# Short convolution moved to token-major layout with shifted copies by DMA, one transpose of the gated product, and a rescheduled set of modulation sums

A Trainium2 kernel in raw Bass, reviewed for correctness before it was run.

## The reference

~~~python
import math
import jax, jax.numpy as jnp
from jax import lax
import numpy as np
D_MODEL = 2048
BATCH = 1
SEQ = 256
DEPTH = 2
EXPAND = 2
W_MIX = EXPAND * D_MODEL
W_CONV = W_MIX // 2
CONV_GROUPS = 16
CONV_WIDTH = 3
N_RET_HEADS = 8
W_RET = W_MIX - W_CONV
RET_DV = W_RET // N_RET_HEADS
RET_DK = RET_DV // 2
W_QK = N_RET_HEADS * RET_DK
RET_CHUNK = 128
ROPE_THETA = 10000.0
NORM_EPS = 1e-6
W_IN_SPLITS = (W_CONV, W_CONV, W_CONV, W_CONV, W_QK, W_QK, W_RET, W_RET)
W_IN_TOTAL = sum(W_IN_SPLITS)
kernel_name = "hybrid_shortconv_retention_parallel_heads"
def _rmsnorm(x, gain):
    xf = x.astype(jnp.float32)
    y = xf * lax.rsqrt(jnp.mean(xf * xf, axis=-1, keepdims=True) + NORM_EPS)
    return (y * gain.astype(jnp.float32)).astype(x.dtype)
def _rope(t, positions):
    half = t.shape[-1] // 2
    inv_freq = ROPE_THETA ** (-jnp.arange(half, dtype=jnp.float32) / half)
    ang = positions.astype(jnp.float32)[..., None] * inv_freq
    cos, sin = jnp.cos(ang)[:, :, None, :], jnp.sin(ang)[:, :, None, :]
    tf = t.astype(jnp.float32)
    t1, t2 = tf[..., :half], tf[..., half:]
    return jnp.concatenate([t1 * cos - t2 * sin, t1 * sin + t2 * cos], axis=-1)
def _causal_short_conv(u, w):
    s = u.shape[1]
    up = jnp.pad(u, ((0, 0), (CONV_WIDTH - 1, 0), (0, 0)))
    return sum(w[k] * up[:, k:k + s] for k in range(CONV_WIDTH))
def _retention_chunkwise(q, k, v):
    b, s, h, dk = q.shape
    dv = v.shape[-1]
    n = s // RET_CHUNK
    log_gamma = jnp.log(1.0 - 2.0 ** (-5.0 - jnp.arange(h, dtype=jnp.float32)))
    idx = jnp.arange(RET_CHUNK, dtype=jnp.float32)
    diff = idx[:, None] - idx[None, :]
    decay_in = jnp.where(diff[None] >= 0,
                         jnp.exp(jnp.maximum(diff, 0.0)[None] * log_gamma[:, None, None]), 0.0)
    zeta = jnp.exp((RET_CHUNK - 1 - idx)[:, None] * log_gamma[None])
    xi = jnp.exp((idx + 1.0)[:, None] * log_gamma[None])
    gamma_chunk = jnp.exp(RET_CHUNK * log_gamma)
    qc = q.reshape(b, n, RET_CHUNK, h, dk)
    kc = k.reshape(b, n, RET_CHUNK, h, dk)
    vc = v.reshape(b, n, RET_CHUNK, h, dv)
    scores = jnp.einsum('bnihd,bnjhd->bnhij', qc, kc) * decay_in[None, None]
    inner = jnp.einsum('bnhij,bnjhe->bnihe', scores, vc)
    kv = jnp.einsum('bnjhd,bnjhe->bnhde', kc * zeta[None, None, :, :, None], vc)
    def step(state, kv_i):
        return gamma_chunk[None, :, None, None] * state + kv_i, state
    _, states_prev = lax.scan(step, jnp.zeros((b, h, dk, dv), jnp.float32), jnp.moveaxis(kv, 1, 0))
    states_prev = jnp.moveaxis(states_prev, 0, 1)
    cross = jnp.einsum('bnihd,bnhde->bnihe', qc, states_prev) * xi[None, None, :, :, None]
    return (inner + cross).reshape(b, s, h, dv)
def _head_groupnorm(y, gain):
    mu = jnp.mean(y, axis=-1, keepdims=True)
    var = jnp.mean(jnp.square(y - mu), axis=-1, keepdims=True)
    yn = (y - mu) * lax.rsqrt(var + NORM_EPS)
    return yn.reshape(y.shape[0], y.shape[1], -1) * gain.astype(jnp.float32)
def _mixer_layer(x, c, positions, norm_pre, norm_post, w_ada, b_ada, w_in, conv_w, gn_gain, w_out):
    b, s, _ = x.shape
    mod = jax.nn.silu(c) @ w_ada + b_ada
    shift, scale, gate = jnp.split(mod, 3, axis=-1)
    h = _rmsnorm(x, norm_pre) * (1.0 + scale[:, None, :]) + shift[:, None, :]
    z = h @ w_in
    offs = list(np.cumsum(W_IN_SPLITS)[:-1])
    gb, gcin, u, g_c, q, k, v, g_r = jnp.split(z, offs, axis=-1)
    y_conv = gb * _causal_short_conv(gcin * u, conv_w)
    y_conv = y_conv * jax.nn.silu(g_c)
    q = _rope(q.reshape(b, s, N_RET_HEADS, RET_DK), positions)
    k = _rope(k.reshape(b, s, N_RET_HEADS, RET_DK), positions) * (RET_DK ** -0.5)
    v = v.reshape(b, s, N_RET_HEADS, RET_DV).astype(jnp.float32)
    ret = _head_groupnorm(_retention_chunkwise(q, k, v), gn_gain).astype(x.dtype)
    y_ret = ret * jax.nn.silu(g_r)
    o = jnp.concatenate([y_conv, y_ret], axis=-1) @ w_out
    return x + gate[:, None, :] * _rmsnorm(o, norm_post)
def setup_inputs(seed: int = 0) -> dict:
    key = jax.random.key(seed)
    ks = jax.random.split(key, 12)
    f32 = jnp.float32
    x = jax.random.normal(ks[0], (BATCH, SEQ, D_MODEL), f32)
    c = jax.random.normal(ks[1], (BATCH, D_MODEL), f32)
    offset = jax.random.randint(ks[2], (BATCH, 1), 0, 1024, dtype=jnp.int32)
    positions = jnp.arange(SEQ, dtype=jnp.int32)[None, :] + offset
    norm_pre = 1.0 + 0.05 * jax.random.normal(ks[3], (DEPTH, D_MODEL), f32)
    norm_post = 1.0 + 0.05 * jax.random.normal(ks[4], (DEPTH, D_MODEL), f32)
    w_ada = 0.1 * D_MODEL ** -0.5 * jax.random.normal(ks[5], (DEPTH, D_MODEL, 3 * D_MODEL), f32)
    b_ada = 0.01 * jax.random.normal(ks[6], (DEPTH, 3 * D_MODEL), f32)
    w_in = D_MODEL ** -0.5 * jax.random.normal(ks[7], (DEPTH, D_MODEL, W_IN_TOTAL), f32)
    conv_w = CONV_WIDTH ** -0.5 * jax.random.normal(ks[8], (DEPTH, CONV_WIDTH, W_CONV), f32)
    gn_gain = 1.0 + 0.05 * jax.random.normal(ks[9], (DEPTH, W_RET), f32)
    w_out = W_MIX ** -0.5 * jax.random.normal(ks[10], (DEPTH, W_MIX, D_MODEL), f32)
    return {"x": x, "c": c, "positions": positions, "norm_pre": norm_pre, "norm_post": norm_post,
            "w_ada": w_ada, "b_ada": b_ada, "w_in": w_in, "conv_w": conv_w,
            "gn_gain": gn_gain, "w_out": w_out}
def reference(x, c, positions, norm_pre, norm_post, w_ada, b_ada, w_in, conv_w, gn_gain, w_out):
    for l in range(DEPTH):
        x = _mixer_layer(x, c, positions, norm_pre[l], norm_post[l], w_ada[l], b_ada[l],
                         w_in[l], conv_w[l], gn_gain[l], w_out[l])
    return x
_drawn_inputs = setup_inputs
def setup_inputs(seed=0):
    import zlib
    import numpy as np
    out = dict(_drawn_inputs(seed))
    spreads = {}
    factors = {'norm_pre': 6.423, 'norm_post': 8.0, 'b_ada': 3.971, 'gn_gain': 200.0}
    for name, (base, spread) in spreads.items():
        noise = np.random.default_rng([zlib.crc32(name.encode()), seed]).standard_normal(out[name].shape)
        drawn = base * np.exp(spread * noise) if base else spread * noise
        out[name] = __import__('jax').numpy.asarray(drawn.astype(out[name].dtype))
    for name, factor in factors.items():
        out[name] = (out[name] * factor).astype(out[name].dtype)
    return out
~~~

## The kernel before

This version passed the check below.

Parts that the change does not touch are left out, as marked.

~~~python
import math
from collections import namedtuple
from contextlib import ExitStack
from itertools import chain
import numpy as np
import concourse.bass as bass
from concourse import mybir
F32 = mybir.dt.float32
F32R = mybir.dt.float32r
I32 = mybir.dt.int32
ALU = mybir.AluOpType
ACT = mybir.ActivationFunctionType
P = 128
D = 2048
S = 256
LAYERS = 2
KT = D // P
NT = S // P
W_CONV = 2048
HEADS = 8
DK, DV = 128, 256
HALF = DK // 2
W_QK = HEADS * DK
CONV_K = 3
EPS = 1e-6
COL_GB, COL_GC, COL_U, COL_G = 0, W_CONV, 2 * W_CONV, 3 * W_CONV
COL_Q = 4 * W_CONV
COL_V = COL_Q + 2 * W_QK
COL_GR = COL_V + HEADS * DV
BLK = 512
TILES = BLK // P
CK = 4
GROUPS = KT // CK
TURNS = 4
NB = D // BLK
OUT_CH = 2 * D // (CK * P)
SLOTS = 4
RING = 4
COL = 32
QK, VV, GR, GC, UU, GG, GB = range(7)
BLOCKS = 7
BLOCK_COL = {VV: COL_V, GR: COL_GR, GC: COL_GC, UU: COL_U, GG: COL_G, GB: COL_GB}
OUT_ORDER = (0, 1, 2, 4, 5, 6, 7, 3)
PRM_B, PRM_PRE, PRM_GN, PRM_C, PRM_CW = 0, 96, 128, 160, 176
PRM = 272
FRONT_GROUPS = ((0, 2), (2, 2), (4, 4), (8, 4), (12, 4))
LAST_GROUP = len(FRONT_GROUPS) - 1
# ... lines 48 to 65 left out
CH = chunk_table()
AT_IN = {(c.l, c.j, c.b, c.g): n for n, c in enumerate(CH) if not c.out}
AT_OUT = {(c.l, c.j, c.g): n for n, c in enumerate(CH) if c.out}
FRONT = len(FRONT_GROUPS) * BLOCKS
HALVES = [sum(c.halves for c in CH[:n]) for n in range(len(CH) + 1)]
SPILL = 2
NEXT = AT_IN[1, 0, 0, 0]
BY_TILES = [(AT_OUT[l, NB - 1, OUT_CH - 2], AT_OUT[l, NB - 1, OUT_CH - 1]) for l in range(LAYERS)] + [(NEXT, NEXT + 1)]
IN_RING = [(n, h) for n, c in enumerate(CH) if n != NEXT for h in range(c.halves)]
RING_NO = {nh: u for u, nh in enumerate(IN_RING)}
UNITS = [(0, g, half, None) for g in range(GROUPS) for half in range(2)]
UNITS += [(1, g, None, i) for i in range(NT) for g in range(2)]
UNITS += [(1, g, half, None) for g in range(2, GROUPS) for half in range(2)]
UNIT = {u: k for k, u in enumerate(UNITS)}
COLUMNS = [(0, g, None) for g in range(len(FRONT_GROUPS))]
COLUMNS += [(1, g, i) for i in range(NT) for g in range(3)] + [(1, 3, None)]
COLUMN = {u: k for k, u in enumerate(COLUMNS)}
COLUMN[1, 2, None] = COLUMN[1, 2, NT - 1]
FRONT_AFTER = [1, 1, 1, 1, 1, 1, 1] + [2, 1, 1, 1, 1, 1, 1] + [2, 1, 1, 1, 1, 1, 1] + [2, 1, 1, 1, 0, 0, 0]
FRONT_AFTER += [0] * BLOCKS
FRONT_CHUNKS = [(2 * g + part, kc) for g, (_, tiles) in enumerate(FRONT_GROUPS) for part in range(2)
                for kc in range(tiles)]
FRONT_FIRST = 2 * FRONT_GROUPS[0][1]
FRONT_BLOCKS = 2 * len(FRONT_GROUPS)
FRONT_VECTOR = {0: (), 1: (), 2: (), 3: (), 4: (1, 3), 5: (1,), 6: (3,)}
FRONT_LATE = 2 * BLOCKS
FRONT_ROW = {2: 2, 4: 3, 8: 4, 11: 5, 15: 6, 18: 7, 22: 8, 25: 9}
FRONT_SUM = {2: 2, 4: 3, 8: 4, 11: 5, 16: 6, 18: 7, 23: 8, 25: 9}
FRONT_MOD = {3: 2, 6: 3, 10: 4, 13: 5, 18: 6, 20: 7, 25: 8, 27: 9}
Steps_at = namedtuple("Steps_at", "rope radd trq qkt v scores p inner stats sgr yn mult tr yrhi yrlo"
                      " gcopy cu trc y0 conv sg gate trg ymul yhi ylo")
USUAL = Steps_at(rope=5, radd=6, trq=6, qkt=8, v=9, scores=7, p=9, inner=9, stats=11, sgr=13, yn=13, mult=14,
                 tr=14, yrhi=16, yrlo=17, gcopy=17, cu=21, trc=21, y0=23, conv=24, sg=25, gate=29, trg=29,
                 ymul=31, yhi=32, ylo=33)
FIRST = Steps_at(rope=2, radd=3, trq=4, qkt=6, v=3, scores=6, p=8, inner=9, stats=11, sgr=7, yn=13, mult=13,
                 tr=17, yrhi=19, yrlo=20, gcopy=99, cu=8, trc=9, y0=11, conv=12, sg=9, gate=10, trg=21,
                 ymul=23, yhi=24, ylo=25)
ALL_TURNS = LAYERS * TURNS
def base(t):
    return AT_IN[0, 0, 0, LAST_GROUP] if t == 0 else AT_IN[t // TURNS, t % TURNS, 0, 0]
def steps(t):
    return FIRST if t == 0 else USUAL
ADA = [(part, g) for g in range(GROUPS) for part in (1, 0)]
ADA_CHUNKS = [[base(t) + s for s in at] for t, at in (
    (1, (11, 13, 15, 17)), (1, (20, 22, 23, 25)), (2, (0, 1, 2, 4)), (2, (7, 8, 10, 12)),
    (2, (15, 16, 18, 19)), (2, (22, 23, 25, 26)), (3, (2, 4, 7, 8)), (3, (12, 13, 15, 16)))]
ADA_SUM = [base(t) + s for t, s in ((1, 18), (1, 26), (2, 5), (2, 12), (2, 20), (2, 27), (3, 10), (3, 18))]
GATE_CHUNKS, GATE_SUM, GATE_AT = (0, 2, 4, 5), 6, 7
def front_after(n):
    at = FRONT_FIRST + sum(FRONT_AFTER[:n])
    return FRONT_CHUNKS[at:at + FRONT_AFTER[n]] if n < FRONT else []
def on_vector(k, kc):
    return kc in FRONT_VECTOR.get(k, (1, 3))
# ... lines 119 to 134 left out
LOADS = load_table()
RINGS = {True: [what for what in LOADS if what[0] == "front"], False: [what for what in LOADS if what[0] != "front"]}
PLACE = {what: i for ring in RINGS.values() for i, what in enumerate(ring)}
# ... lines 138 to 145 left out
STAGED = stage_values()
def build(nc, x, c, positions, norm_pre, norm_post, w_ada, b_ada, w_in, conv_w, gn_gain, w_out,
          consts, decay, out):
    ctx = ExitStack()
    with ctx:
        top = [-(-nc.sbuf_base // 64) * 64]
        def place(name, shape, dt=F32, at=None):
            offset = top[0] if at is None else at
            t = nc.alloc_sbuf_tensor_at(name, shape, dt, offset=offset)
# ... lines 155 to 162 left out
        def sem(name):
            return ctx.enter_context(nc.semaphore(name))
# ... lines 165 to 199 left out
        rows, _ = place("rows", [P, 2, D], F32, at_h)
        og, _ = place("og", [P, NT, D], F32, at_h + 4 * 2 * D)
        part, _ = place("part", [P, BLOCKS, NT, BLK], F32, at_yc)
        next_hi, _ = place("next_hi", [P, 2, 2, BLK], F32R, at_yr)
        next_lo, _ = place("next_lo", [P, 2, 2, BLK], F32R, at_yr + 4 * 4 * BLK)
        front_stage, _ = place("front_stage", [P, SLOTS, CK, BLK], F32, at_yr)
        c_cols, _ = place("c_cols", [P, KT, COL], F32, at_r4)
        def wide(t):
            return t[:, :, :].rearrange("p a s -> p (a s)")
        def tok(t):
            return wide(t).rearrange("p (i n) -> p i n", i=NT)
        def psum(name):
            return ctx.enter_context(nc.psum_tensor(name, [P, NT, BLK], F32))
        Z = [psum("Z0"), psum("Z1")]
        A, B = psum("A"), psum("B")
        def four(t):
            return t[:, :, :].rearrange("p a (q s) -> p (a q) s", q=2)
        s_par = sem("params_loaded")
# ... lines 218 to 264 left out
        s_sgr = sem("silu_gr_done")
        s_mult = sem("heads_gated")
        s_tr = sem("heads_transposed")
        s_yrhi = sem("yret_hi_done")
        s_yrlo = sem("yret_split")
        s_cu = sem("cu_done")
        s_trc = sem("cu_transposed")
        s_y0 = sem("conv_last_tap")
        s_cv = sem("conv_done")
        s_sg = sem("silu_g_done")
        s_gate = sem("conv_gate_done")
        s_trg = sem("conv_gate_transposed")
        s_ym = sem("yconv_done")
        s_yhi = sem("yconv_hi_done")
# ... lines 279 to 287 left out
        class Chain:
            def __init__(self, eng, s):
                self.eng, self.s, self.n = eng, s, 0
            def then(self, ins):
                ins.then_inc(self.s, 1)
                self.n += 1
            def wait(self):
                self.eng.wait_ge(self.s, self.n)
        def slot_of(n):
# ... lines 297 to 299 left out
        def z_free(q):
            return s_z[q % 2], (q - FRONT) // 2 + 1
        def taken(t, b):
            if t == 0:
                return {QK: (s_zc, 1), GR: (s_sgr, 1), UU: (s_cu, 1), GG: (s_sg, 1), GB: (s_gate, 1)}[b]
# ... lines 305 to 323 left out
        def gc_buf(t):
            return part[:, GC, :, :] if t == 0 else tok(R3)
        def cu_buf(t):
            return part[:, UU, :, :] if t == 0 else tok(R2)
        def sg_buf(t):
            return part[:, GG, :, :] if t == 0 else tok(R3)
        def gate_buf(t):
            return part[:, GB, :, :] if t == 0 else tok(R2)
        def sgr_buf(t):
            return part[:, GR, :, :] if t == 0 else tok(R2)
        def yn_buf(t):
            return part[:, QK, :, :] if t == 0 else tok(R1)
        def p_buf(t):
            at = part[:, VV, :, :].rearrange("p a s -> p (a s)") if t < 2 else wide(R4)
            return at[:, 0:2 * 3 * P].rearrange("p (h s) -> p h s", h=2)
        def cu_bank(t):
            return four(A if t == 0 else B)
        def gate_bank(t):
            return four(B if t == 0 else A)
        def w_bufs(n, h):
            if n == NEXT:
                return next_hi[:, h, :, :], next_lo[:, h, :, :]
            u = RING_NO[n, h] % RING
# ... lines 347 to 363 left out
        def _(sp):
# ... lines 365 to 368 left out
            for what in LOADS:
# ... lines 370 to 388 left out
                elif kind == "ada":
                    part_, g = ADA[n]
                    col = part_ * D + g * BLK
                    sp.dma_start(dst, rows_of(w_ada[1, :, :], kc)[:, :, col:col + BLK]).then_inc(s_stage[slot], 16)
                elif kind == "gate":
                    col = 2 * D + (n % NB) * BLK
                    sp.dma_start(dst, rows_of(w_ada[n // NB, :, :], kc)[:, :, col:col + BLK])\
                        .then_inc(s_stage[slot], 16)
                else:
                    ch = CH[n]
                    if ch.out:
                        src = rows_of(w_out[ch.l, :, :], OUT_ORDER[ch.g])[:, :, ch.j * BLK:(ch.j + 1) * BLK]
                        sp.dma_start(dst, src).then_inc(s_stage[slot], 16)
                    else:
                        tiles = 2 * ch.halves
# ... lines 404 to 409 left out
                        else:
                            col = BLOCK_COL[ch.b] + ch.j * BLK
                            sp.dma_start(dst[:, 0:tiles, :], src[:, :, col:col + BLK]).then_inc(s_stage[slot], 16)
                    if n == 4:
                        sp.dma_start(dec[:, :, :], decay[0, :, :, :]).then_inc(s_dec, 16)
# ... lines 415 to 425 left out
        def _(act):
            N = nc.scalar
# ... lines 428 to 487 left out
            for l in range(LAYERS):
# ... lines 489 to 494 left out
                act.dma_start(R1[48 * l:48 * l + 48, 2, 0:P],
                              conv_w[l, :, :].rearrange("k (r q) -> (k r) q", q=P)).then_inc(s_par, 16)
            for i in range(NT):
                act.dma_start(pos_i[:, i:i + 1], positions[0, i * P:(i + 1) * P].rearrange("(p o) -> p o", o=1))\
                    .then_inc(s_pos, 16)
            act.wait_ge(s_prm, 2)
            act.wait_ge(s_ones, 2)
            N.activation(c_cols[:, :, 0], prm[:, PRM_C:PRM_C + KT], ACT.Silu).then_inc(s_cs, 1)
            N.activation(c_silu[:, :], prm[:, PRM_C:PRM_C + KT], ACT.Silu).then_inc(s_cs, 1)
            act.wait_ge(s_x, 32)
            for i in range(NT):
# ... lines 506 to 509 left out
            for n, ch in enumerate(CH):
                cast(n, 0)
                if n - SPILL < BLOCKS and n >= SPILL:
                    m = n - SPILL
                    act.wait_ge(s_pe, HALVES[m + 1])
                    N.copy(part[:, m, :, :], Z[m % 2][:, :, :]).then_inc(s_part, 1)
                if n < FRONT and ch.b == 0 and ch.g < LAST_GROUP:
                    x_scaled(ch.g + 1)
                if n == FRONT_LATE:
                    h_full(0, *FRONT_GROUPS[ch.g])
                if n == AT_IN[0, 0, 0, 2]:
                    act.wait_ge(s_ang, 1)
                    N.activation(sin_t[:, :, :], wide(R2)[:, 0:NT * HALF], ACT.Sin).then_inc(s_sin, 1)
                    N.activation(cos_t[:, :, :], wide(R2)[:, 0:NT * HALF], ACT.Sin, scale=0.5).then_inc(s_sin, 1)
                if n == NEXT + 1:
                    x_squares(0)
# ... lines 526 to 528 left out
                if ch.out and ch.j == 0 and ch.g == 2:
                    act.wait_ge(s_pe, HALVES[AT_OUT[ch.l, 0, 0]])
                    gate_bias = b_ada[ch.l, 2 * D:3 * D]
                    act.dma_start(rows[:, 0, :], gate_bias.partition_broadcast(P)).then_inc(s_rows, 16)
                    act.dma_start(rows[:, 1, :], norm_post[ch.l, :].partition_broadcast(P)).then_inc(s_rows, 16)
                if n == NEXT:
                    square(0, NB - 1, 0)
# ... lines 536 to 547 left out
                for t in turn_of(n):
                    at, s = steps(t), n - base(t)
                    if s == at.qkt:
# ... lines 551 to 553 left out
                        else:
                            act.wait_ge(*taken(t - 1, GB))
                        N.copy(R3[:, :, :], four(B)).then_inc(s_qkt, 1)
                    if s == at.v and t > 0:
                        act.wait_ge(s_pe, z_done(t, VV))
                        act.wait_ge(s_in, t)
                        N.copy(v_sb[:, :, :], z_of(t, VV)).then_inc(taken(t, VV)[0], 1)
                    if s == at.sgr:
                        if t == 0:
                            act.wait_ge(s_fin, fin(GR))
                        else:
                            act.wait_ge(s_pe, z_done(t, GR))
                            act.wait_ge(s_rope, t + 1)
                        N.activation(sgr_buf(t), z_of(t, GR), ACT.Silu).then_inc(taken(t, GR)[0], 1)
                    if s == at.yn:
                        act.wait_ge(s_rs, t + 1)
                        act.wait_ge(s_trq, t + 1)
                        for q in range(4):
                            h, i = divmod(q, 2)
                            ins = N.activation(yn_buf(t)[:, i, h * DV:(h + 1) * DV], B[:, h, i * DV:(i + 1) * DV],
                                               ACT.Identity, bias=nb4[:, q:q + 1], scale=rs4[:, q:q + 1])
                        ins.then_inc(s_yn, 1)
                    if s == at.yrhi:
                        act.wait_ge(s_tr, t + 1)
                        for e in range(TILES):
                            k = 4 * (t % TURNS) + e
                            gain = prm[:, PRM_GN + KT * (t // TURNS) + k:PRM_GN + KT * (t // TURNS) + k + 1]
                            ins = N.activation(YR[:, k, 0:S], four(A)[:, e, :], ACT.Copy, scale=gain)
                        ins.then_inc(s_yrhi, 1)
                    if s == at.gcopy and t > 0:
                        act.wait_ge(s_pe, z_done(t, GC))
                        act.wait_ge(s_sc, t + 1)
                        N.copy(gc_buf(t), z_of(t, GC)).then_inc(taken(t, GC)[0], 1)
                    if s == at.y0:
                        act.wait_ge(s_trc, t + 1)
                        act.wait_ge(s_in, t + 1)
                        if t:
                            act.wait_ge(s_ylo, t)
                        for e in range(TILES):
                            w = PRM_CW + 48 * (t // TURNS) + KT * (CONV_K - 1) + 4 * (t % TURNS) + e
                            ins = N.activation(R4[:, e, :], cu_bank(t)[:, e, :], ACT.Copy, scale=prm[:, w:w + 1])
                        ins.then_inc(s_y0, 1)
                    if s == at.sg:
                        if t == 0:
                            act.wait_ge(s_fin, fin(GG))
                        else:
                            act.wait_ge(s_pe, z_done(t, GG))
                            act.wait_ge(*taken(t, UU))
                        N.activation(sg_buf(t), z_of(t, GG), ACT.Silu).then_inc(taken(t, GG)[0], 1)
                    if s == at.yhi:
                        act.wait_ge(s_ym, t + 1)
                        N.copy(YC[:, 4 * (t % TURNS):4 * (t % TURNS) + 4, 0:S], R4[:, :, :]).then_inc(s_yhi, 1)
            squares(1, NB - 1)
        @block.vector
        def _(dve):
            V = nc.vector
            me = Chain(dve, s_vd)
            def low(n, h):
# ... lines 612 to 615 left out
            def ada_chunk(what, kc, count):
                i = PLACE[what]
                dve.wait_ge(s_stage[i % SLOTS], STAGED[what])
                if kc == 0:
                    m, g = count // GROUPS, 0
                    dve.wait_ge(s_sum, FRONT_BLOCKS + min(m, len(ADA)))
                    if m > len(ADA):
                        dve.wait_ge(s_gsum, m - len(ADA))
                else:
                    dve.wait_ge(s_adac, count)
                for a in range(CK):
# ... lines 627 to 633 left out
                    if a < CK - 1:
                        me.then(ins)
                        me.wait()
                    else:
                        ins.then_inc(s_adac, 1)
            def mods(k, l, part_, k0, tiles, bank):
                dve.wait_ge(s_sum, k + 1)
                cols = slice(part_ * KT + k0, part_ * KT + k0 + tiles)
                me.then(V.tensor_reduce(c_sum[:, 0:tiles], bank[:, 0:P * tiles].rearrange("p (t r) -> p t r", r=P),
                                        mybir.AxisListType.X, ALU.add))
                me.wait()
                V.tensor_tensor(mod[:, l, cols], c_sum[:, 0:tiles],
                                prm[:, PRM_B + 48 * l + cols.start:PRM_B + 48 * l + cols.stop], ALU.add)\
                    .then_inc(s_mod, 1)
            def gains(l, k0, tiles, count):
                dve.wait_ge(s_mod, count)
                V.scalar_tensor_tensor(ga[:, l, k0:k0 + tiles], mod[:, l, KT + k0:KT + k0 + tiles], 1.0,
                                       prm[:, PRM_PRE + KT * l + k0:PRM_PRE + KT * l + k0 + tiles],
                                       ALU.add, ALU.mult).then_inc(s_ga, 1)
            def h_split(l, g, half, i=None):
                k, lo = unit_tiles(half), tokens(i)
# ... lines 655 to 660 left out
                dve.wait_ge(s_hhi, unit + 1)
                V.tensor_tensor(H[:, k, hi], tmp, H[:, k, lo].bitcast(F32), ALU.subtract).then_inc(s_h, 1)
            def variance(src, col):
                var = var2[:, col:col + 1]
                me.then(V.tensor_reduce(var, src, mybir.AxisListType.X, ALU.add))
                me.wait()
                V.tensor_scalar(var, var, 1.0 / D, EPS, ALU.mult, ALU.add).then_inc(s_var, 1)
            def diagonal(i):
                V.tensor_scalar(diag[:, i, :], ident[:, 0:P], rs2[:, NT + i:NT + i + 1], None, ALU.mult)\
# ... lines 670 to 677 left out
            def gate_row(l, nb):
# ... lines 679 to 681 left out
                me.then(V.tensor_tensor(wide(R1)[:, 0:BLK], B[:, 0, :], rows[:, 0, cols], ALU.add))
                me.wait()
                V.tensor_tensor(wide(R1)[:, 0:BLK], wide(R1)[:, 0:BLK], rows[:, 1, cols], ALU.mult)\
                    .then_inc(s_gp, 1)
# ... lines 686 to 689 left out
            def x_new(l, i, piece):
# ... lines 691 to 696 left out
                cols = slice(piece * D // 2, (piece + 1) * D // 2)
                V.scalar_tensor_tensor(xt[:, i, cols], og[:, i, cols], rs2[:, i:i + 1], xt[:, i, cols],
                                       ALU.mult, ALU.add).then_inc(s_xn, 1)
            def x_end(i):
                dve.wait_ge(s_xsq, 2 + 2 * i + 2)
                variance(xsq[:, i, :], NT + i)
            def front_rows(k, kc):
                tile, sem_, value = front_tile(k, kc)
                at, rows_ = front_rows_of(k, kc)
                sums = front_acc(k)[:, 0:P * FRONT_GROUPS[k // 2][1]]
                dve.wait_ge(sem_, value)
                first = min(FRONT_VECTOR.get(k, (1, 3)))
                if kc == first:
                    dve.wait_ge(s_sum, k - 1)
                for a in range(rows_):
# ... lines 712 to 714 left out
                    else:
                        me.wait()
                        ins = V.scalar_tensor_tensor(sums, tile[:, a, :], c_a, sums, ALU.mult, ALU.add)
                    me.then(ins)
                me.wait()
                dve.sem_inc(s_fv, 1)
            def front_row(k):
# ... lines 722 to 740 left out
            for i, (col, n) in enumerate(((PRM_PRE, 80), (PRM_B, 96), (PRM_CW, 96))):
                dve.wait_ge(s_tp, i + 1)
                V.tensor_copy(prm[:, col:col + n], (Z[0], Z[0], Z[1])[i][:, i % 2, 0:n]).then_inc(s_prm, 1)
            dve.wait_ge(s_prm, 3)
            dve.wait_ge(s_xsq, 2)
            V.tensor_scalar(var2[:, NT:2 * NT], xsq[:, :, 0], 1.0 / D, EPS, ALU.mult, ALU.add).then_inc(s_var, 1)
            front_row(0)
            front_mods(0)
# ... lines 749 to 752 left out
            for n, ch in enumerate(CH):
                low(n, 0)
                for m in range(BLOCKS, FRONT):
# ... lines 756 to 763 left out
                    dst = v_sb[:, :, :] if (was.g, was.b) == (LAST_GROUP, VV) else part[:, was.b, :, :]
                    V.tensor_tensor(dst, Z[m % 2][:, :, :], part[:, was.b, :, :], ALU.add).then_inc(s_fin, 1)
                if n == FRONT_LATE:
                    front_split(ch.g)
# ... lines 768 to 821 left out
                for t in turn_of(n):
                    at, s = steps(t), n - base(t)
                    if s == at.rope:
# ... lines 825 to 832 left out
                        else:
                            dve.wait_ge(s_pe, z_done(t, QK))
                            dve.wait_ge(s_trg if t > 1 else s_trq, t)
                        V.tensor_tensor(r1, z, every[0], ALU.mult)
                        V.tensor_tensor(r2, z, every[1], ALU.mult).then_inc(taken(t, QK)[0], 1)
                    if s == at.radd:
                        r1, r2 = (wide(r).rearrange("p (o e f) -> p o e f", e=2, f=HALF) for r in (R1, R2))
                        dve.wait_ge(*taken(t, QK))
                        V.tensor_tensor(r1[:, :, 0, :], r1[:, :, 0, :], r2[:, :, 1, :], ALU.subtract)
                        V.tensor_tensor(r1[:, :, 1, :], r1[:, :, 1, :], r2[:, :, 0, :], ALU.add).then_inc(s_rope, 1)
                    if s == at.p:
                        dve.wait_ge(s_sc, t + 1)
                        dve.wait_ge(s_dec, 16 * (t + 1))
                        if t == 1:
                            dve.wait_ge(s_in, 1)
                        for h in range(2):
                            V.tensor_tensor(p_buf(t)[:, h, 0:S], A[:, h, 0:S], dec[:, h, :], ALU.mult)
                            ins = V.tensor_tensor(p_buf(t)[:, h, S:S + P], A[:, h, S:S + P], dec[:, h, 0:P], ALU.mult)
                        ins.then_inc(s_p, 1)
                    if s == at.stats:
                        dve.wait_ge(s_in, t + 1)
                        for q in range(4):
                            me.then(V.bn_stats(stats[:, q, :], B[:, q // 2, (q % 2) * DV:(q % 2 + 1) * DV]))
                        me.wait()
                        if t:
                            dve.wait_ge(s_rs, t)
# ... lines 859 to 861 left out
                    if s == at.mult:
                        dve.wait_ge(s_yn, t + 1)
                        dve.wait_ge(*taken(t, GR))
                        V.tensor_tensor(yn_buf(t), yn_buf(t), sgr_buf(t), ALU.mult).then_inc(s_mult, 1)
                    if s == at.yrlo:
# ... lines 867 to 873 left out
                    if s == at.cu:
                        if t == 0:
                            dve.wait_ge(s_fin, fin(UU))
                        else:
                            dve.wait_ge(s_pe, z_done(t, UU))
                            dve.wait_ge(*taken(t, GC))
                        V.tensor_tensor(cu_buf(t), z_of(t, UU), gc_buf(t), ALU.mult).then_inc(taken(t, UU)[0], 1)
                    if s == at.conv:
                        dve.wait_ge(s_y0, t + 1)
                        for back in (1, 2):
                            for e in range(TILES):
                                w = PRM_CW + 48 * (t // TURNS) + KT * (CONV_K - 1 - back) + 4 * (t % TURNS) + e
                                ins = V.scalar_tensor_tensor(R4[:, e, back:S], cu_bank(t)[:, e, 0:S - back],
                                                             prm[:, w:w + 1], R4[:, e, back:S], ALU.mult, ALU.add)
                                if back == 1:
                                    me.then(ins)
                            if back == 1:
                                me.wait()
                        ins.then_inc(s_cv, 1)
                    if s == at.gate:
                        if t == 0:
                            dve.wait_ge(s_fin, fin(GB))
                        else:
                            dve.wait_ge(s_pe, z_done(t, GB))
                            dve.wait_ge(s_trc, t + 1)
                        dve.wait_ge(*taken(t, GG))
                        V.tensor_tensor(gate_buf(t), z_of(t, GB), sg_buf(t), ALU.mult).then_inc(taken(t, GB)[0], 1)
                    if s == at.ymul:
                        dve.wait_ge(s_trg, t + 1)
                        dve.wait_ge(s_cv, t + 1)
                        V.tensor_tensor(R4[:, :, :], gate_bank(t), R4[:, :, :], ALU.mult).then_inc(s_ym, 1)
                    if s == at.ylo:
                        dve.wait_ge(s_yhi, t + 1)
                        k = slice(4 * (t % TURNS), 4 * (t % TURNS) + 4)
                        V.tensor_tensor(YC[:, k, S:2 * S], R4[:, :, :], YC[:, k, 0:S].bitcast(F32), ALU.subtract)\
                            .then_inc(s_ylo, 1)
            for i in range(NT):
                o_end(1, i)
                for piece in range(2):
                    x_new(1, i, piece)
        @block.gpsimd
        def _(pool):
            G = nc.gpsimd
            me = Chain(pool, s_pd)
            def step(ins):
                me.then(ins)
                me.wait()
            def rstd(k, cols):
                pool.wait_ge(s_var, k)
                G.tensor_tensor(rs2[:, cols], var2[:, cols], mhalf[:, cols], ALU.pow).then_inc(s_pow, 1)
            step(G.memset(mhalf[:, :], -0.5))
            rstd(1, slice(NT, 2 * NT))
            ang, u, m = (wide(R2)[:, i * NT * HALF:(i + 1) * NT * HALF] for i in range(3))
            pool.wait_ge(s_pos, 16 * NT)
            pool.wait_ge(s_par, 16 * 10)
            step(G.tensor_copy(pos_f[:, :], pos_i[:, :]))
            for i in range(NT):
# ... lines 931 to 947 left out
            pool.sem_inc(s_ang, 1)
            pool.wait_ge(s_sin, 2)
            half_angle = cos_t[:, :, :]
            step(G.tensor_tensor(half_angle, half_angle, half_angle, ALU.mult))
            step(G.tensor_scalar(half_angle, half_angle, -2.0, 1.0, ALU.mult, ALU.add))
            pool.sem_inc(s_tab, 1)
            for t in range(ALL_TURNS):
                pool.wait_ge(s_mv, t + 1)
                if t:
                    pool.wait_ge(s_yn, t)
                me.then(G.tensor_scalar(rs4[:, :], mv[:, :, 1], EPS, None, ALU.add))
                me.wait()
                me.then(G.tensor_tensor(rs4[:, :], rs4[:, :], mhalf[:, :], ALU.pow))
                me.then(G.tensor_scalar(nb4[:, :], mv[:, :, 0], -1.0, None, ALU.mult))
                me.wait()
                G.tensor_tensor(nb4[:, :], nb4[:, :], rs4[:, :], ALU.mult).then_inc(s_rs, 1)
                if t == TURNS - 1:
# ... lines 965 to 970 left out
        def _(pe):
            T = nc.tensor
            I = ident[:, 0:P]
# ... lines 974 to 1051 left out
            def x_columns(l, g, tile=None):
# ... lines 1053 to 1057 left out
                ins.then_inc(s_xt, 1)
            def turned(dst, src):
                for e in range(4):
                    for i in range(NT):
# ... lines 1062 to 1075 left out
            for n, ch in enumerate(CH):
# ... lines 1077 to 1087 left out
                if n not in chain(*BY_TILES):
                    z_wait(n)
                    for h in range(ch.halves):
# ... lines 1091 to 1093 left out
                        if ch.out and ch.j == 0 and h == 0:
                            g = OUT_ORDER[ch.g]
                            pe.wait_ge(s_ylo if g < GROUPS else s_yrlo, TURNS * ch.l + g % GROUPS + 1)
                        pe.wait_ge(s_lo, HALVES[n] + h + 1)
                        for i in range(NT):
# ... lines 1099 to 1102 left out
                if n < FRONT and ch.g < LAST_GROUP:
                    if ch.b == 1:
                        pe.wait_ge(s_tmp, FRONT_GROUPS[ch.g + 1][0] // 2)
                        front_columns(ch.g + 1)
                if n in FRONT_SUM:
# ... lines 1108 to 1111 left out
                for m, at_n in enumerate(ADA_SUM):
                    if n == at_n:
                        pe.wait_ge(s_adac, GROUPS * (m + 1))
                        pe.wait_ge(s_mod, FRONT_BLOCKS + m)
                        t, s = max((t, n - base(t)) for t in turn_of(n))
                        if s < USUAL.scores:
                            pe.wait_ge(s_ym, t)
                        elif s < USUAL.tr:
                            pe.wait_ge(s_p, t + 1)
                        else:
                            pe.wait_ge(s_yrlo, t + 1)
                        over_partitions(A[:, 0, :])
                if ch.out and ch.g == GATE_SUM:
                    m = NB * ch.l + ch.j
                    pe.wait_ge(s_adac, GROUPS * (len(ADA) + m + 1))
                    pe.wait_ge(s_cv, TURNS * (ch.l + 1))
                    if m:
                        pe.wait_ge(s_gp, m)
                    T.matmul(B[:, 0, :], ones[:, :], acc[:, :], start=True, stop=True).then_inc(s_gsum, 1)
                for t in turn_of(n):
                    at, s = steps(t), n - base(t)
                    if s == at.trq:
                        pe.wait_ge(s_rope, t + 1)
                        if t == 0:
                            pe.wait_ge(s_tmp, group_units(0, GROUPS - 1))
                        else:
                            pe.wait_ge(s_cv, t)
                            pe.wait_ge(s_yn, t)
                        if t == TURNS:
                            pe.wait_ge(s_tmp, group_units(1, GROUPS - 1))
                        turned(four(B), tok(R1)).then_inc(s_trq, 1)
                    if s == at.scores:
                        pe.wait_ge(s_qkt, t + 1)
                        if t:
                            pe.wait_ge(s_ym if t > 1 else s_cv, t)
                        pe.wait_ge(s_mod, FRONT_BLOCKS + sum(m_at + 2 <= n for m_at in ADA_SUM))
                        for h in range(2):
                            q, k = R3[:, h, :], R3[:, 2 + h, :]
                            T.matmul(A[:, h, 0:S], k[:, 0:P], q, start=True, stop=True)
                            ins = T.matmul(A[:, h, S:S + P], k[:, P:S], q[:, P:S], start=True, stop=True)
                        ins.then_inc(s_sc, 1)
                    if s == at.inner:
                        pe.wait_ge(s_p, t + 1)
                        if t == 0:
                            pe.wait_ge(s_fin, fin(VV))
                        else:
                            pe.wait_ge(*taken(t, VV))
                        for h in range(2):
                            v0, v1 = (v_sb[:, i, h * DV:(h + 1) * DV] for i in range(NT))
# ... lines 1161 to 1163 left out
                            ins = T.matmul(B[:, h, DV:2 * DV], p[:, h, 2 * P:3 * P], v1, start=False, stop=True)
                        ins.then_inc(s_in, 1)
                    if s == at.tr:
                        pe.wait_ge(s_mult, t + 1)
                        pe.wait_ge(s_p, t + 1 if t else 2)
                        pe.wait_ge(s_mod, FRONT_BLOCKS + sum(m_at + 2 <= n for m_at in ADA_SUM))
                        if t == 1:
                            pe.wait_ge(s_yrlo, 1)
                        turned(four(A), yn_buf(t)).then_inc(s_tr, 1)
                    if s == at.trc:
                        pe.wait_ge(*taken(t, UU))
                        if t:
                            pe.wait_ge(s_yn, t + 1)
                        else:
                            pe.wait_ge(s_p, 1)
                        if t == 1:
                            pe.wait_ge(s_ym, 1)
                        turned(cu_bank(t), cu_buf(t)).then_inc(s_trc, 1)
                    if s == at.trg:
                        pe.wait_ge(*taken(t, GB))
                        pe.wait_ge(s_yrlo if t else s_yn, t + 1 if t else 2)
                        pe.wait_ge(s_mod, FRONT_BLOCKS + sum(m_at + 2 <= n for m_at in ADA_SUM))
                        turned(gate_bank(t), gate_buf(t)).then_inc(s_trg, 1)
def constants():
    f = (np.float32(10000.0) ** (-np.arange(HALF, dtype=np.float32) / np.float32(HALF))).astype(np.float32)
    cst = np.zeros((P, P + HALF), np.float32)
    cst[:, :P] = np.eye(P, dtype=np.float32)
    cst[:, P:] = f[None, :]
    gamma = 1.0 - 2.0 ** (-5.0 - np.arange(HEADS))
# ... lines 1193 to 1196 left out
_INS = ["x", "c", "positions", "norm_pre", "norm_post", "w_ada", "b_ada", "w_in", "conv_w", "gn_gain", "w_out"]
def kernel(**inputs):
# ... lines 1199 to 1202 left out
    for name in _INS:
        a = np.ascontiguousarray(inputs[name])
        arrays[f"in_{name}"] = a
        args.append(nc.dram_tensor(f"in_{name}", a.shape, mybir.dt.from_np(a.dtype), kind="ExternalInput").ap())
    for name, a in zip(("consts", "decay"), constants()):
        arrays[name] = a
        args.append(nc.dram_tensor(name, a.shape, F32, kind="ExternalInput").ap())
    args.append(nc.dram_tensor("out", (1, S, D), F32, kind="ExternalOutput").ap())
# ... lines 1211 to 1214 left out
~~~

## The change

The causal three-tap convolution is computed with tokens on partitions, so `cu` no longer has to be transposed through PSUM. The ACT queue copies `cu` one and two tokens back into scratch that borrows YC and YR space. Broadcast rows of `conv_w` are loaded as taps, and VectorE multiplies and adds into R4. The gate is applied before transposing, so one PE transpose per turn replaces two and the split into YC reads PSUM directly. The layer-1 modulation chunks and sums are moved to fit the new schedule.

~~~diff
--- before.py
+++ after.py
@@ -92,25 +92,26 @@
 FRONT_ROW = {2: 2, 4: 3, 8: 4, 11: 5, 15: 6, 18: 7, 22: 8, 25: 9}
 FRONT_SUM = {2: 2, 4: 3, 8: 4, 11: 5, 16: 6, 18: 7, 23: 8, 25: 9}
 FRONT_MOD = {3: 2, 6: 3, 10: 4, 13: 5, 18: 6, 20: 7, 25: 8, 27: 9}
 Steps_at = namedtuple("Steps_at", "rope radd trq qkt v scores p inner stats sgr yn mult tr yrhi yrlo"
-                      " gcopy cu trc y0 conv sg gate trg ymul yhi ylo")
+                      " gcopy cu back tap sg gate ymul trg yhi ylo")
 USUAL = Steps_at(rope=5, radd=6, trq=6, qkt=8, v=9, scores=7, p=9, inner=9, stats=11, sgr=13, yn=13, mult=14,
-                 tr=14, yrhi=16, yrlo=17, gcopy=17, cu=21, trc=21, y0=23, conv=24, sg=25, gate=29, trg=29,
-                 ymul=31, yhi=32, ylo=33)
+                 tr=14, yrhi=16, yrlo=17, gcopy=17, cu=21, back=22, tap=(22, 24, 25), sg=25, gate=29,
+                 ymul=30, trg=30, yhi=32, ylo=33)
 FIRST = Steps_at(rope=2, radd=3, trq=4, qkt=6, v=3, scores=6, p=8, inner=9, stats=11, sgr=7, yn=13, mult=13,
-                 tr=17, yrhi=19, yrlo=20, gcopy=99, cu=8, trc=9, y0=11, conv=12, sg=9, gate=10, trg=21,
-                 ymul=23, yhi=24, ylo=25)
+                 tr=17, yrhi=19, yrlo=20, gcopy=99, cu=8, back=9, tap=(9, 14, 15), sg=9, gate=10,
+                 ymul=17, trg=21, yhi=23, ylo=24)
 ALL_TURNS = LAYERS * TURNS
+MOST = 112
 def base(t):
     return AT_IN[0, 0, 0, LAST_GROUP] if t == 0 else AT_IN[t // TURNS, t % TURNS, 0, 0]
 def steps(t):
     return FIRST if t == 0 else USUAL
 ADA = [(part, g) for g in range(GROUPS) for part in (1, 0)]
 ADA_CHUNKS = [[base(t) + s for s in at] for t, at in (
-    (1, (11, 13, 15, 17)), (1, (20, 22, 23, 25)), (2, (0, 1, 2, 4)), (2, (7, 8, 10, 12)),
-    (2, (15, 16, 18, 19)), (2, (22, 23, 25, 26)), (3, (2, 4, 7, 8)), (3, (12, 13, 15, 16)))]
-ADA_SUM = [base(t) + s for t, s in ((1, 18), (1, 26), (2, 5), (2, 12), (2, 20), (2, 27), (3, 10), (3, 18))]
+    (1, (10, 12, 15, 16)), (1, (20, 23, 26, 27)), (2, (3, 4, 7, 8)), (2, (12, 15, 16, 18)),
+    (2, (22, 23, 26, 27)), (3, (3, 4, 7, 8)), (3, (12, 15, 16, 18)), (3, (22, 23, 26, 27)))]
+ADA_SUM = [base(t) + s for t, s in ((1, 18), (1, 27), (2, 10), (2, 20), (2, 27), (3, 10), (3, 20), (3, 27))]
 GATE_CHUNKS, GATE_SUM, GATE_AT = (0, 2, 4, 5), 6, 7
 def front_after(n):
     at = FRONT_FIRST + sum(FRONT_AFTER[:n])
     return FRONT_CHUNKS[at:at + FRONT_AFTER[n]] if n < FRONT else []
@@ -202,8 +203,12 @@
         part, _ = place("part", [P, BLOCKS, NT, BLK], F32, at_yc)
         next_hi, _ = place("next_hi", [P, 2, 2, BLK], F32R, at_yr)
         next_lo, _ = place("next_lo", [P, 2, 2, BLK], F32R, at_yr + 4 * 4 * BLK)
         front_stage, _ = place("front_stage", [P, SLOTS, CK, BLK], F32, at_yr)
+        taps = [place(f"taps{j}", [P, CONV_K, BLK], F32, at_yr + 4 * 2 * S * 4 * (j + 1) + (0 if j else 4 * 2 * S * 4))[0]
+                for j in range(TURNS - 1)]
+        behind = [place(f"behind{j}", [P, 2, NT, BLK], F32, at_yc + 4 * 2 * S * 4 * j)[0] for j in range(TURNS)]
+        behind_0, _ = place("behind_0", [P, 2, NT, BLK], F32, at_yr + 4 * 2 * S * 4)
         c_cols, _ = place("c_cols", [P, KT, COL], F32, at_r4)
         def wide(t):
             return t[:, :, :].rearrange("p a s -> p (a s)")
         def tok(t):
@@ -267,10 +272,11 @@
         s_tr = sem("heads_transposed")
         s_yrhi = sem("yret_hi_done")
         s_yrlo = sem("yret_split")
         s_cu = sem("cu_done")
-        s_trc = sem("cu_transposed")
-        s_y0 = sem("conv_last_tap")
+        s_taps = sem("conv_taps_loaded")
+        s_zero = sem("first_tokens_zeroed")
+        s_back = [sem(f"cu_moved_back{n}") for n in (1, 2)]
         s_cv = sem("conv_done")
         s_sg = sem("silu_g_done")
         s_gate = sem("conv_gate_done")
         s_trg = sem("conv_gate_transposed")
@@ -335,10 +341,13 @@
             return part[:, QK, :, :] if t == 0 else tok(R1)
         def p_buf(t):
             at = part[:, VV, :, :].rearrange("p a s -> p (a s)") if t < 2 else wide(R4)
             return at[:, 0:2 * 3 * P].rearrange("p (h s) -> p h s", h=2)
-        def cu_bank(t):
-            return four(A if t == 0 else B)
+        def behind_buf(t):
+            return behind[t % TURNS] if t else behind_0
+        def tap_row(t, k):
+            row = taps[t % TURNS][:, k, :] if t % TURNS < TURNS - 1 else v_sb[:, k, :] if k < 2 else acc2[:, :]
+            return row.rearrange("p (o f) -> p o f", o=1).broadcast_to([P, NT, BLK])
         def gate_bank(t):
             return four(B if t == 0 else A)
         def w_bufs(n, h):
             if n == NEXT:
@@ -556,8 +565,10 @@
                         N.copy(R3[:, :, :], four(B)).then_inc(s_qkt, 1)
                     if s == at.v and t > 0:
                         act.wait_ge(s_pe, z_done(t, VV))
                         act.wait_ge(s_in, t)
+                        if t == TURNS:
+                            act.wait_ge(s_cv, t)
                         N.copy(v_sb[:, :, :], z_of(t, VV)).then_inc(taken(t, VV)[0], 1)
                     if s == at.sgr:
                         if t == 0:
                             act.wait_ge(s_fin, fin(GR))
@@ -572,8 +583,18 @@
                             h, i = divmod(q, 2)
                             ins = N.activation(yn_buf(t)[:, i, h * DV:(h + 1) * DV], B[:, h, i * DV:(i + 1) * DV],
                                                ACT.Identity, bias=nb4[:, q:q + 1], scale=rs4[:, q:q + 1])
                         ins.then_inc(s_yn, 1)
+                    if s == (at.yn if t else 2):
+                        if t == 0:
+                            act.wait_ge(s_ga, len(FRONT_GROUPS))
+                        else:
+                            act.wait_ge(s_cv, t)
+                        j = t % TURNS
+                        for k in range(CONV_K):
+                            row = conv_w[t // TURNS, k, j * BLK:(j + 1) * BLK]
+                            dst = taps[j][:, k, :] if j < TURNS - 1 else v_sb[:, k, :] if k < 2 else acc2[:, :]
+                            act.dma_start(dst, row.partition_broadcast(P)).then_inc(s_taps, 16)
                     if s == at.yrhi:
                         act.wait_ge(s_tr, t + 1)
                         for e in range(TILES):
                             k = 4 * (t % TURNS) + e
@@ -583,27 +604,28 @@
                     if s == at.gcopy and t > 0:
                         act.wait_ge(s_pe, z_done(t, GC))
                         act.wait_ge(s_sc, t + 1)
                         N.copy(gc_buf(t), z_of(t, GC)).then_inc(taken(t, GC)[0], 1)
-                    if s == at.y0:
-                        act.wait_ge(s_trc, t + 1)
-                        act.wait_ge(s_in, t + 1)
-                        if t:
-                            act.wait_ge(s_ylo, t)
-                        for e in range(TILES):
-                            w = PRM_CW + 48 * (t // TURNS) + KT * (CONV_K - 1) + 4 * (t % TURNS) + e
-                            ins = N.activation(R4[:, e, :], cu_bank(t)[:, e, :], ACT.Copy, scale=prm[:, w:w + 1])
-                        ins.then_inc(s_y0, 1)
+                    if s == at.back:
+                        act.wait_ge(*taken(t, UU))
+                        act.wait_ge(s_zero, t + 1)
+                        cu, b = cu_buf(t), behind_buf(t)
+                        for n_back in (1, 2):
+                            to = b[:, n_back - 1, :, :]
+                            moved = s_back[n_back - 1]
+                            act.dma_start(to[n_back:n_back + MOST, :, :], cu[0:MOST, :, :]).then_inc(moved, 16)
+                            act.dma_start(to[n_back + MOST:P, :, :], cu[MOST:P - n_back, :, :]).then_inc(moved, 16)
+                            act.dma_start(to[0:n_back, 1, :], cu[P - n_back:P, 0, :]).then_inc(moved, 16)
                     if s == at.sg:
                         if t == 0:
                             act.wait_ge(s_fin, fin(GG))
                         else:
                             act.wait_ge(s_pe, z_done(t, GG))
                             act.wait_ge(*taken(t, UU))
                         N.activation(sg_buf(t), z_of(t, GG), ACT.Silu).then_inc(taken(t, GG)[0], 1)
                     if s == at.yhi:
-                        act.wait_ge(s_ym, t + 1)
-                        N.copy(YC[:, 4 * (t % TURNS):4 * (t % TURNS) + 4, 0:S], R4[:, :, :]).then_inc(s_yhi, 1)
+                        act.wait_ge(s_trg, t + 1)
+                        N.copy(YC[:, 4 * (t % TURNS):4 * (t % TURNS) + 4, 0:S], gate_bank(t)).then_inc(s_yhi, 1)
             squares(1, NB - 1)
         @block.vector
         def _(dve):
             V = nc.vector
@@ -699,8 +721,27 @@
                                        ALU.mult, ALU.add).then_inc(s_xn, 1)
             def x_end(i):
                 dve.wait_ge(s_xsq, 2 + 2 * i + 2)
                 variance(xsq[:, i, :], NT + i)
+            def conv_tap(t, n_back):
+                row, b = tap_row(t, CONV_K - 1 - n_back), behind_buf(t)
+                if n_back == 0:
+                    dve.wait_ge(s_taps, 16 * CONV_K * (t + 1))
+                    dve.wait_ge(s_in, t + 1)
+                    if t:
+                        dve.wait_ge(s_trg, t)
+                    dve.wait_ge(*taken(t, UU))
+                    me.then(V.tensor_tensor(tok(R4), cu_buf(t), row, ALU.mult))
+                    return
+                at_ = b[:, n_back - 1, :, :]
+                dve.wait_ge(s_back[n_back - 1], 48 * (t + 1))
+                me.then(V.tensor_tensor(at_, at_, row, ALU.mult))
+                me.wait()
+                ins = V.tensor_tensor(tok(R4), tok(R4), at_, ALU.add)
+                if n_back == CONV_K - 1:
+                    ins.then_inc(s_cv, 1)
+                else:
+                    me.then(ins)
             def front_rows(k, kc):
                 tile, sem_, value = front_tile(k, kc)
                 at, rows_ = front_rows_of(k, kc)
                 sums = front_acc(k)[:, 0:P * FRONT_GROUPS[k // 2][1]]
@@ -877,36 +918,27 @@
                         else:
                             dve.wait_ge(s_pe, z_done(t, UU))
                             dve.wait_ge(*taken(t, GC))
                         V.tensor_tensor(cu_buf(t), z_of(t, UU), gc_buf(t), ALU.mult).then_inc(taken(t, UU)[0], 1)
-                    if s == at.conv:
-                        dve.wait_ge(s_y0, t + 1)
-                        for back in (1, 2):
-                            for e in range(TILES):
-                                w = PRM_CW + 48 * (t // TURNS) + KT * (CONV_K - 1 - back) + 4 * (t % TURNS) + e
-                                ins = V.scalar_tensor_tensor(R4[:, e, back:S], cu_bank(t)[:, e, 0:S - back],
-                                                             prm[:, w:w + 1], R4[:, e, back:S], ALU.mult, ALU.add)
-                                if back == 1:
-                                    me.then(ins)
-                            if back == 1:
-                                me.wait()
-                        ins.then_inc(s_cv, 1)
+                    for n_back in range(CONV_K):
+                        if s == at.tap[n_back]:
+                            conv_tap(t, n_back)
                     if s == at.gate:
                         if t == 0:
                             dve.wait_ge(s_fin, fin(GB))
                         else:
                             dve.wait_ge(s_pe, z_done(t, GB))
-                            dve.wait_ge(s_trc, t + 1)
+                            dve.wait_ge(s_cv, t + 1)
                         dve.wait_ge(*taken(t, GG))
                         V.tensor_tensor(gate_buf(t), z_of(t, GB), sg_buf(t), ALU.mult).then_inc(taken(t, GB)[0], 1)
                     if s == at.ymul:
-                        dve.wait_ge(s_trg, t + 1)
+                        dve.wait_ge(*taken(t, GB))
                         dve.wait_ge(s_cv, t + 1)
-                        V.tensor_tensor(R4[:, :, :], gate_bank(t), R4[:, :, :], ALU.mult).then_inc(s_ym, 1)
+                        V.tensor_tensor(tok(R4), gate_buf(t), tok(R4), ALU.mult).then_inc(s_ym, 1)
                     if s == at.ylo:
                         dve.wait_ge(s_yhi, t + 1)
                         k = slice(4 * (t % TURNS), 4 * (t % TURNS) + 4)
-                        V.tensor_tensor(YC[:, k, S:2 * S], R4[:, :, :], YC[:, k, 0:S].bitcast(F32), ALU.subtract)\
+                        V.tensor_tensor(YC[:, k, S:2 * S], gate_bank(t), YC[:, k, 0:S].bitcast(F32), ALU.subtract)\
                             .then_inc(s_ylo, 1)
             for i in range(NT):
                 o_end(1, i)
                 for piece in range(2):
@@ -950,10 +982,21 @@
             half_angle = cos_t[:, :, :]
             step(G.tensor_tensor(half_angle, half_angle, half_angle, ALU.mult))
             step(G.tensor_scalar(half_angle, half_angle, -2.0, 1.0, ALU.mult, ALU.add))
             pool.sem_inc(s_tab, 1)
+            def zeros(t):
+                for n_back in (1, 2):
+                    ins = G.memset(behind_buf(t)[0:n_back, n_back - 1, 0, :], 0.0)
+                    if n_back == 1:
+                        me.then(ins)
+                me.wait()
+                ins.then_inc(s_zero, 1)
+            pool.wait_ge(s_ga, len(FRONT_GROUPS))
+            zeros(0)
             for t in range(ALL_TURNS):
                 pool.wait_ge(s_mv, t + 1)
+                if t:
+                    zeros(t)
                 if t:
                     pool.wait_ge(s_yn, t)
                 me.then(G.tensor_scalar(rs4[:, :], mv[:, :, 1], EPS, None, ALU.add))
                 me.wait()
@@ -1114,9 +1157,9 @@
                         pe.wait_ge(s_adac, GROUPS * (m + 1))
                         pe.wait_ge(s_mod, FRONT_BLOCKS + m)
                         t, s = max((t, n - base(t)) for t in turn_of(n))
                         if s < USUAL.scores:
-                            pe.wait_ge(s_ym, t)
+                            pe.wait_ge(s_ylo, t)
                         elif s < USUAL.tr:
                             pe.wait_ge(s_p, t + 1)
                         else:
                             pe.wait_ge(s_yrlo, t + 1)
@@ -1134,17 +1177,18 @@
                         pe.wait_ge(s_rope, t + 1)
                         if t == 0:
                             pe.wait_ge(s_tmp, group_units(0, GROUPS - 1))
                         else:
-                            pe.wait_ge(s_cv, t)
                             pe.wait_ge(s_yn, t)
+                        if t > 1:
+                            pe.wait_ge(s_ylo, t - 1)
                         if t == TURNS:
                             pe.wait_ge(s_tmp, group_units(1, GROUPS - 1))
                         turned(four(B), tok(R1)).then_inc(s_trq, 1)
                     if s == at.scores:
                         pe.wait_ge(s_qkt, t + 1)
                         if t:
-                            pe.wait_ge(s_ym if t > 1 else s_cv, t)
+                            pe.wait_ge(s_ylo if t > 1 else s_p, t)
                         pe.wait_ge(s_mod, FRONT_BLOCKS + sum(m_at + 2 <= n for m_at in ADA_SUM))
                         for h in range(2):
                             q, k = R3[:, h, :], R3[:, 2 + h, :]
                             T.matmul(A[:, h, 0:S], k[:, 0:P], q, start=True, stop=True)
@@ -1169,22 +1213,13 @@
                         pe.wait_ge(s_mod, FRONT_BLOCKS + sum(m_at + 2 <= n for m_at in ADA_SUM))
                         if t == 1:
                             pe.wait_ge(s_yrlo, 1)
                         turned(four(A), yn_buf(t)).then_inc(s_tr, 1)
-                    if s == at.trc:
-                        pe.wait_ge(*taken(t, UU))
-                        if t:
-                            pe.wait_ge(s_yn, t + 1)
-                        else:
-                            pe.wait_ge(s_p, 1)
-                        if t == 1:
-                            pe.wait_ge(s_ym, 1)
-                        turned(cu_bank(t), cu_buf(t)).then_inc(s_trc, 1)
                     if s == at.trg:
-                        pe.wait_ge(*taken(t, GB))
+                        pe.wait_ge(s_ym, t + 1)
                         pe.wait_ge(s_yrlo if t else s_yn, t + 1 if t else 2)
                         pe.wait_ge(s_mod, FRONT_BLOCKS + sum(m_at + 2 <= n for m_at in ADA_SUM))
-                        turned(gate_bank(t), gate_buf(t)).then_inc(s_trg, 1)
+                        turned(gate_bank(t), tok(R4)).then_inc(s_trg, 1)
 def constants():
     f = (np.float32(10000.0) ** (-np.arange(HALF, dtype=np.float32) / np.float32(HALF))).astype(np.float32)
     cst = np.zeros((P, P + HALF), np.float32)
     cst[:, :P] = np.eye(P, dtype=np.float32)
~~~

## The check

The check is the build for the chip, then a run in the instruction-level simulator with its race detector on. The run must end, and the outputs must be finite and agree with the reference within bounds. The ways it can end:

A. it passes
B. a data race: two accesses to the same memory (SBUF, PSUM or DRAM) that nothing orders, a PSUM bank conflict among them
C. a semaphore race: a wait that different increments can meet, or an increment or clear that is not ordered with a wait and can change what the wait sees
D. deadlock or hang: instructions wait on each other for ever, whether the build finds the cycle, the simulator stops, or the run times out
E. NaN or inf turns up in an output or on the way
F. wrong values: finite, but they differ from the reference by more than the check allows
G. a read of memory that was never written or still holds another tile's data, or an access out of bounds
H. the build refuses the kernel: no space, an operand or instruction that the hardware rules do not allow, or a check of the builder such as low-precision accumulation
I. the chip stops the program with an error

## The review, before the run

**Shift geometry.** For `n_back` = 1, partitions 1..112 and 113..127 come from `cu[0:112]` and `cu[112:127]`. Partition 0 of tile 1 comes from `cu[127, 0]`, and partition 0 of tile 0 is zeroed. For 2 the pieces are 2..113, 114..127, 0..1 of tile 1, and 0..1 of tile 0. All bytes are covered and none twice. Tap `CONV_K - 1 - n_back` matches the reference.

**Counts.** Each `s_back` semaphore gets 3 × 16 per turn against `48 * (t + 1)`. `s_taps` gets 48 per turn against `16 * CONV_K * (t + 1)`. The next turn's DMAs wait on `s_cv` or on the next `cu`, so they cannot satisfy an earlier wait.

**Scratch aliases.**
- `behind[j]` is 8192 bytes, exactly YC's turn j. It overlays `part` pairs (QK,VV), (GR,GC), (UU,GG) and GB. `zeros(t)` follows `s_mv` of turn t, after VectorE has finished turn 0's `part` reads. In layer 1 it also follows layer 0's output matmuls, through `s_in`.
- YC is rewritten after `s_trg`, which follows `s_ym` and the last tap.
- `behind_0` sits in YR turn 1. ACT waits `s_cv` ≥ 1 at turn 1 step 13, before `yrhi` at 16.
- `taps0` and `taps1` share YR turn 2. The `s_cv` ≥ t wait orders the reload, and also YR's own write at turn 2.
- Turn 3 uses `v_sb` and `acc2`. `s_rs` implies `inner(3)` has read `v_sb`, and `if t == TURNS: act.wait_ge(s_cv, t)` protects the next V copy. The visible waits in `ada_chunk` suggest a single accumulator, so `acc2` looks idle after the front.

**Zero memsets.** `me.wait()` comes after the second memset, so `s_zero` rests on in-order completion. The first memset is also ordered through `s_rs`, `s_yn` and `mult`. For turn 0, `mult` is step 13 and tap 1 is step 14, so this closes.

**R2 and R4.** `gate` overwrites `cu` in R2 only after `s_cv`, which follows both `s_back` waits. Tap 0 waits `s_in` (P in R4 consumed) and `s_trg` (previous transpose read). The next P write follows `s_sc`, later in PE order than `trg`. From `cu` to `ymul`, same-engine dependences go through `me.wait()`, `s_cv` or `taken`.

**PSUM.**
- Bank B: `trg(0)` waits `s_yn` ≥ 2. The next writer is `trq(2)`, which waits `s_ylo` ≥ 1.
- Bank A: `trg(t)` waits `s_yrlo` and `s_mod`. `scores(t+1)` waits `s_ylo`. `scores(1)` waits `s_p` ≥ 1, and `tr(0)` waits `s_p` ≥ 2.
- Sums at step 10 wait `s_p`; those at 18, 20 and 27 wait `s_yrlo`. A sum at 27 plus 2 is ≤ 30, so `trg` counts its `s_mod`.
- At output chunk 7 PE waits for `s_ylo` ≥ 4, so layer-transition uses of A are safe.

**Progress.** Tap 0 of turn 0 (step 9) waits for `inner` at the same step. VectorE's visible loop ends with the turn steps, so its weight splits for that chunk come first. PE's wait for the modulation chunk at step 27 has the same form as the old pair at (2,12). Step 30 chains `ymul` to `trg`; `yhi` is 32 and `ylo` 33. No cycle found.

**Build.** `partition_broadcast` on the ACT queue was already in use. The DMAs move fp32 to fp32 if `v_sb` is F32, which its matmul partner `p_buf` suggests. Two more semaphores and no new SBUF are needed.

**Least trusted place.** `wait_ge(s_ga, len(FRONT_GROUPS))` is the only visible guard on turn 0's first writes over `front_stage`. It holds if the last `gains` follows both modulation parts of the last front group, and that code is not shown. ACT probably also waits on that shift to form H before step 30. A second unknown is whether hidden code, such as `turn_of`, takes a maximum over `Steps_at`, which now holds a tuple. The `gcopy=99` sentinel makes that unlikely.

Chances: A 73%, B 12%, C 2%, D 4%, E 1%, F 3%, G 1%, H 4%, I 0%.

Forecast: A

## The result

The version passed the check. It also gave the right result on a Trainium2 chip.

## Why

The check passed, and the chip gave the right result. No run left out a single wait, so each "what would have broken it" below is reasoned and not run.

**The shifted copies are complete.** Three DMAs per shift cover every row except the first `n_back` tokens, which `zeros(t)` fills. The piece `to[0:n_back, 1, :]` from `cu[P - n_back:P, 0, :]` carries tokens 126 and 127 into the second tile. Without that piece and the memset, those rows would still hold whatever the borrowed space held before. `wait_ge(s_back[n_back - 1], 48 * (t + 1))` needs all 3 × 16 increments of the turn. The next turn's copies wait for the next `cu`, which VectorE issues after these taps, so later increments cannot fill the count.

**`cu` is overwritten only after its last reader.** For turns after 0, `cu_buf` and `gate_buf` are both R2. Tap 2 stands at step 25 and `gate` at 29, where `dve.wait_ge(s_cv, t + 1)` sits in the `else` branch. Turn 0 is different: `gate=10` comes before taps 14 and 15, with no `s_cv` wait. That is right, because `part[:, GB]` and `part[:, UU]` are separate. Had the wait been outside the `else`, VectorE would have stopped at step 10 for an increment it makes itself at step 15, and the kernel would hang.

**The zeros are in place before tap 1.** `s_zero` is attached to the second memset, and `me.wait()` comes after both, so for the first memset `s_zero` rests on in-order completion. Pool passes that wait before it produces `s_rs`. ACT's `yn` waits on `s_rs`, and VectorE's `mult` waits on `s_yn`. In turn 0, `mult` is step 13 and tap 1 is step 14; in later turns they are 14 and 24.

**Borrowed space.**
- `taps0` and `taps1` are both at `at_yr + 16384`, which is YR of turn 2. `behind_0` is YR of turn 1. ACT waits `s_cv` ≥ t at step 13, and `yrhi` writes YR at step 16.
- In layer 1, ACT's `yn` waits `s_trq` just before the tap load. `trq` stands after layer 0's output matmuls in PE order, so the old YR has been read.
- In turn 3 the taps go to `v_sb` and `acc2`. The wait on `s_rs` at `yn` implies that `inner` has consumed `v_sb`.
- `yhi` overwrites `behind[t % TURNS]` only after `s_trg`, which follows `s_ym` and `s_cv`.

**PSUM.** The gated product now stays in bank pair A (B for turn 0) until `ylo`, two steps later than its last use, by `ymul`, before the change (one step later in turn 0). The waits were moved to match: for t > 1, `scores` and `trq` wait on `s_ylo`. With `s_ym` left in `scores`, the reads at steps 32 and 33 would be protected only indirectly: `radd`, at step 34 of the same count, follows `ylo` in VectorE order, and `trq` waits for `s_rope`. Modulation sums now fall at steps 10, 18, 20 and 27. A sum at 27 satisfies `m_at + 2 <= n` at `trg`, step 30, so `trg` waits for its `s_mod`.

**Values.** Tap `CONV_K - 1 - n_back` multiplies the copy `n_back` tokens back, as in the reference. Gating before one transpose changes the layout, not the arithmetic meaning.

The evidence does not settle which waits are strictly needed, since several are also implied by others, nor whether the new schedule is faster.

## On a chip

A simulator pass is no proof for the chip; the DMA page of the Trainium skill says only the full count means that all data has landed, and the code waits for 48 per three copies. Here the chip run gave the right result, which closes this for that run only; how many runs were made, and how fast they were, rests on nothing shown.

## The review in hindsight

The forecast of A was right. The deciding steps were the shift geometry ("All bytes are covered and none twice"), the counts of 48 on `s_back` and `s_taps`, and the byte-level map of what each scratch buffer overlays. The step that followed the first memset through `s_rs`, `s_yn` and `mult` gave a second ground, beside the in-order completion on which `s_zero` rests.

One sentence is right as written but covers the later turns alone: "`gate` overwrites `cu` in R2 only after `s_cv`". In turn 0 `cu` is not in R2. Turn 0 gates at step 10, before taps 1 and 2, without that wait, and is safe only because its buffers are separate slices of `part`. The review did not treat that case, which is also where a misplaced wait would have hung VectorE. The remark that `if t == TURNS` protects the V copy is correct, but the order already follows from `yhi` of turn 3 waiting on `s_trg`.

## What to carry to other kernels

When a stage moves and its scratch borrows another buffer's bytes, write out the byte ranges and name the last reader and first writer for each turn, with the first turn and the layer change treated separately. When a PSUM result gains a later reader, check that the waits of every next writer cover that reader as well as all the earlier ones. For several DMAs on one semaphore, wait for the full sum and show that no later DMA's increments can fill the count. Check too that no engine waits on a semaphore which only its own later instruction raises.
